# A change to a kernel

A Trainium2 kernel in Tile. Each change is traced through the code before it is run; then its result is given, and at the end why.

## The inputs

From the reference program:

~~~python
D_MODEL = 1024
BATCH = 1
SEQ = 512
DEPTH = 2
PLE_DIM = 256
Q_BLOCK = 128
RNN_WIDTH = 512
RNN_BLOCKS = 8
CONV_WIDTH = 4
LRU_C = 8.0
DSA_HEADS = 8
DSA_HEAD_DIM = 64
IDX_HEADS = 4
IDX_DIM = 64
DSA_TOPK_MAX = 256
MLA_HEADS = 16
MLA_Q_LORA = 512
MLA_KV_LORA = 256
MLA_NOPE = 64
MLA_ROPE = 32
MLA_V = 64
ROPE_BASE = 10000.0
D_FF = 4 * D_MODEL
DN_ALPHA = (2 * DEPTH) ** 0.25
DN_BETA = (8 * DEPTH) ** -0.25
LN_EPS = 1e-5
RMS_EPS = 1e-6
N_EVEN = (DEPTH + 1) // 2
N_ODD = DEPTH // 2
EVEN_SPLITS = (RNN_WIDTH, RNN_WIDTH, DSA_HEADS * DSA_HEAD_DIM, DSA_HEAD_DIM, DSA_HEAD_DIM,
               IDX_HEADS * IDX_DIM, IDX_DIM, IDX_HEADS)
EVEN_IN = sum(EVEN_SPLITS)
EVEN_MIX = RNN_WIDTH + DSA_HEADS * DSA_HEAD_DIM
MLA_DOWN = MLA_Q_LORA + MLA_KV_LORA + MLA_ROPE
MLA_MIX = MLA_HEADS * MLA_V
CTX_LEN = 256
GRID_W = 64
BLOCK = 128
WINDOW = 128
EPS = 1e-6
N_MOD = 6
D_FF_2 = 4 * D_MODEL
A_HEADS = 4
A_HEAD_DIM = D_MODEL // 8
A_WIDTH = A_HEADS * A_HEAD_DIM
B_HEADS = 8
def setup_inputs(seed=0):
    out = dict(first_inputs(seed))
    for name, value in second_inputs(seed + 1).items():
        if name != "x":
            out[name + "_2"] = value
    return out
def setup_inputs(seed=0):
    import zlib
    import numpy as np
    out = dict(_drawn_inputs(seed))
    spreads = {}
    factors = {'hy_conv_b': 6.707,
     'hy_ga_b': 8.0,
     'hy_gx_b': 8.0,
     'mla_q_norm': 8.0,
     'mla_kv_norm': 8.0,
     'norm1_g_2': 3.348,
     'mlstm_norm_g_2': 8.0,
     'swa_q_norm_g_2': 8.0,
     'swa_k_norm_g_2': 8.0,
     'swa_sink_2': 8.0,
     'c_q_norm_g_2': 8.0,
     'c_k_norm_g_2': 8.0}
    for name, (base, spread) in spreads.items():
        noise = np.random.default_rng([zlib.crc32(name.encode()), seed]).standard_normal(out[name].shape)
        drawn = base * np.exp(spread * noise) if base else spread * noise
        out[name] = __import__('jax').numpy.asarray(drawn.astype(out[name].dtype))
    for name, factor in factors.items():
        out[name] = (out[name] * factor).astype(out[name].dtype)
    return out
~~~

## The kernel

This version passes the check below. Parts that the changes do not touch are left out, as marked.

~~~python
import math
from contextlib import ExitStack, contextmanager
import concourse.bass as bass
import concourse.tile as tile
from concourse import mybir
from concourse._compat import with_exitstack
F32 = mybir.dt.float32
F32R = mybir.dt.float32r
BF = mybir.dt.bfloat16
AF = mybir.ActivationFunctionType
ALU = mybir.AluOpType
PSUM = bass.MemoryType.PSUM
P = 128
D = 1024
S = 512
NT = 4
# ... lines 17 to 21 left out
class Net:
    def __init__(self, ctx, tc, a):
        self.tc, self.nc, self.a = tc, tc.nc, a
# ... lines 25 to 36 stand in the diff
    def const(self, shape, dt=F32, name="c"):
        return self.cp.tile(shape, dt, name=self.nm(name))
    def raw(self, shape):
        return self.rawp.tile(shape, F32, tag="raw", name=self.nm("raw"))
    def wt(self, shape):
        return self.wtp.tile(shape, F32R, tag="wt", name=self.nm("wt"))
    def xrow(self):
        return self.xp.tile([P, D], F32, tag="x", name=self.nm("x"))
    def act(self, shape, dt=F32R):
        return self.actp.tile(list(shape), dt, tag="act", name=self.nm("act"))
    def sm(self, shape, dt=F32, tag="s", bufs=8):
        return self.smp.tile(list(shape), dt, tag=tag, name=self.nm("sm"), bufs=bufs)
    def ps(self, tag, shape=(P, 512)):
        pool, bufs = self.pst[tag]
        return pool.tile(list(shape), F32, tag=tag, name=self.nm(tag), bufs=bufs)
    @contextmanager
    def psum(self, **bufs):
        old = dict(self.pst)
        with self.tc.tile_pool(name=self.nm("ps"), bufs=1, space=PSUM) as p:
# ... lines 56 to 64 stand in the diff
    def split(self, hi, lo, src, scale=None):
        nc = self.nc
        if scale is None:
            nc.scalar.copy(hi, src)
            nc.vector.tensor_tensor(lo, src, hi.bitcast(F32), op=ALU.subtract)
# ... lines 70 to 85 stand in the diff
            self.nc.tensor.matmul(ps, lhsT=l, rhs=r, start=(i == 0), stop=(i == len(seq) - 1))
    def kview(self, w):
        return w.rearrange("(k p) n -> p k n", p=P)
    def bcast(self, t, vec):
        self.nc.sync.dma_start(t, bass.AP(tensor=vec.tensor, offset=vec.offset, ap=[[0, P], [1, vec.shape[0]]]))
        return t
    def new_xT(self, T=S, nk=8):
        return [[self.act([P, 4, T]) for _ in range(nk // 4)] for _ in range(2)]
    def xk(self, xT, k):
        return xT[0][k // 4][:, k % 4, :], xT[1][k // 4][:, k % 4, :]
    def to_T(self, row, xT, t, nk=8, c0=0):
        nc = self.nc
        for g in range(nk // 4):
            ps = self.ps("tp", [P, 4, P])
# ... lines 100 to 107 left out
    def layer_norm(self, row, g, b):
        nc = self.nc
        st = self.sm([P, 2, 6], tag="st", bufs=4)
# ... lines 111 to 114 left out
        rs = self.sm([P, 1])
        self.rsqrt(rs, mv[:, 1:2], 1.0, 1e-5)
# ... lines 117 to 143 stand in the diff
        nh = DFF // 512
        def up(c):
            hid = [self.act([P, 4, T]) for _ in range(2)]
            def ev(base):
                def f(i, ps):
                    r = tmp("r", [P, T], 2)
                    nc.scalar.activation(r, ps, AF.Relu)
                    nc.scalar.activation(hid[0][:, base + i, :], r, AF.Square)
                    q = tmp("q", [P, T], 2)
                    nc.vector.tensor_tensor(q, r, r, op=ALU.mult)
                    nc.vector.tensor_tensor(hid[1][:, base + i, :], q, hid[0][:, base + i, :].bitcast(F32), op=ALU.subtract)
                return f
            for s in range(2):
                c0 = c * 512 + s * 256
                self.lin_fm([w1v[:, :, c0:c0 + 256]], xT, T, ev(2 * s))
# ... lines 159 to 169 stand in the diff
            hid = up(c)
            if prev is not None:
                down(c - 1, prev)
            prev = hid
# ... lines 174 to 182 stand in the diff
    def setup(self):
        nc, a = self.nc, self.a
        self.ident = self.const([P, P], name="ident")
        nc.sync.dma_start(self.ident, a["c_ident"])
# ... lines 187 to 191 left out
        nc.vector.tensor_copy(self.identb, self.ident)
        nc.vector.tensor_copy(self.trib, self.tri)
# ... lines 194 to 199 stand in the diff
            rows.append(r)
        for i in range(2):
            xT = self.new_xT()
            for t in range(NT):
                self.to_T(rows[t], xT, t)
            if i == 0:
                mixT = self.hybrid(xT)
                w_out = a["hy_w_out"][0]
            else:
                mixT = self.mla(xT)
                w_out = a["mla_w_out"][0]
            with self.scope("post") as tmp:
                self.post(i, rows, mixT, w_out, tmp)
        return rows
# ... lines 214 to 220 stand in the diff
            nc.vector.scalar_tensor_tensor(z, z, ALPHA, ps, op0=ALU.mult, op1=ALU.add)
            if h == 1:
                self.layer_norm(rows[t], g1, b1)
                self.to_T(rows[t], hT, t)
        self.lin_tm(w_out, mixT, NT, ev)
        def evg(h, t, ps):
# ... lines 227 to 233 stand in the diff
        g2, b2 = (self.bcast(tmp(n[-1], [P, D]), a[n][i]) for n in ("ln2_g", "ln2_b"))
        def acc(h, t, ps, c):
            z = rows[t][:, h * 512:(h + 1) * 512]
            nc.vector.tensor_tensor(z, z, ps, op=ALU.add)
# ... lines 238 to 262 stand in the diff
        w = lambda c0, c1: wv[:, :, c0:c1]
        mixT = [[None, None], [None, None]]
        with self.scope("hy") as base:
            kk = base("kk")
            v = base("v", [P, NT, 64])
            iw = base("iw", [P, NT, 4])
            with self.scope("idx") as tmp:
# ... lines 270 to 272 left out
                def ev(i, ps):
                    nc.scalar.copy(ikk[0:64, :], ps[0:64])
                    nc.vector.tensor_copy(ikk[64:128, :], ps[0:64])
                    nc.scalar.copy(iwT, ps[64:68])
                self.lin_fm([w(1920, 1988)], xT, S, ev, tiles=[(0, 68)])
                pw = self.ps("tp", [P, NT, 4])
# ... lines 279 to 285 left out
                def ev(i, ps):
                    nc.scalar.copy(kk[0:64, :], ps[0:64])
                    nc.vector.tensor_copy(kk[64:128, :], ps[0:64])
                    nc.scalar.copy(vT, ps[64:128])
                self.lin_fm([w(1536, 1664)], xT, S, ev)
                pv = self.ps("tp", [P, NT, 64])
# ... lines 292 to 309 left out
    def select(self, t, iq, ikk, iw, base, tmp):
        nc = self.nc
        W = (t + 1) * P
        sc = tmp("sc", bufs=2)[:, :W]
        for h in range(4):
# ... lines 315 to 318 left out
            if h == 0:
                nc.vector.tensor_scalar(sc, ps[:, :W], 0.0, iw[:, t, 0:1], op0=ALU.max, op1=ALU.mult)
            else:
                r = tmp("r")
# ... lines 323 to 328 stand in the diff
            nc.vector.match_replace(sc, m8, sc, SENT)
        d = self.dm(t, base)
        nc.vector.tensor_scalar(sc, sc, 0.5 * SENT, BIG, op0=ALU.is_gt, op1=ALU.mult)
        nc.vector.tensor_tensor(d[:, :W], d[:, :W], sc, op=ALU.add)
# ... lines 333 to 339 left out
    def dsa(self, t, q, kk, v, d, mixT, tmp):
        nc = self.nc
        W = (t + 1) * P
        pt = [tmp(f"pt{e}", [P, NT, 4, P]) for e in range(2)]
        for h in range(8):
# ... lines 345 to 349 left out
            nc.scalar.activation(dh[:, :W], d[:, :W], AF.Copy, scale=2.0 ** -(h + 1))
            mn = self.sm([P, 1])
            nl = tmp("nl", bufs=3)
            nc.vector.tensor_tensor_reduce(out=nl[:, :W], in0=ps[:, :W], in1=dh[:, :W], scale=1.0, scalar=3e38,
                                           op0=ALU.add, op1=ALU.min, accum_out=mn)
            self.softmax_neg(nl[:, :W], nl[:, :W], mn)
            pp = self.ps("tp", [P, NT, P])
# ... lines 357 to 362 stand in the diff
                nc.tensor.matmul(po[par * 64:par * 64 + 64], lhsT=v[:, kb, :], rhs=pt[par][:, kb],
                                 start=(kb == 0), stop=(kb == t))
        sl = slice(t * P, (t + 1) * P)
        self.split(mixT[0][1][:, :, sl], mixT[1][1][:, :, sl], po)
    def rg_lru(self, w, xT, mixT, tmp):
        nc, a = self.nc, self.a
        pr = tmp("pr", [32, P])
# ... lines 370 to 372 left out
        pp = self.ps("tp", [P, 32])
# ... lines 374 to 390 left out
        for c in range(2):
            def ev(i, ps):
                f = 2 * c + i
                xr, y = un[:, f, :], xc[:, f, :]
                nc.scalar.copy(xr, ps)
                nc.vector.tensor_scalar(y, xr, pm[:, 12 + f:13 + f], pm[:, 16 + f:17 + f], op0=ALU.mult, op1=ALU.add)
                for j in range(3):
                    d = 3 - j
                    nc.vector.scalar_tensor_tensor(y[:, d:], xr[:, :S - d], pm[:, 4 * j + f:4 * j + f + 1], y[:, d:],
                                                   op0=ALU.mult, op1=ALU.add)
            self.lin_fm([w(c * 256, c * 256 + 256)], xT, S, ev)
        for f in range(4):
            pa, px = self.ps("mm"), self.ps("mm")
            nc.tensor.matmul(pa, lhsT=bd[0][:, f, :], rhs=xc[:, f, :], start=True, stop=True)
            nc.tensor.matmul(px, lhsT=bd[1][:, f, :], rhs=xc[:, f, :], start=True, stop=True)
            r, t, q = tmp("r"), tmp("t"), tmp("q")
            nc.scalar.activation(r, pa, AF.Tanh, scale=0.5, bias=hb[:, f:f + 1])
# ... lines 408 to 413 stand in the diff
            nc.vector.scalar_tensor_tensor(xc[:, f, :], r, 1.0, xc[:, f, :], op0=ALU.add, op1=ALU.mult)
        for f in range(4):
            nc.scalar.activation(un[:, f, :], un[:, f, :], AF.Sqrt, scale=-0.25)
# ... lines 417 to 419 left out
        for c in range(2):
            def ev(i, ps):
                f = 2 * c + i
                y, u = tmp("r"), tmp("q")
                nc.scalar.copy(y, ps)
                nc.scalar.activation(u, ps, AF.Square)
                nc.vector.tensor_scalar(u, u, 0.044715, 1.0, op0=ALU.mult, op1=ALU.add)
                nc.vector.tensor_tensor(u, u, y, op=ALU.mult)
                nc.scalar.activation(u, u, AF.Tanh, scale=GELU_C)
                nc.vector.scalar_tensor_tensor(u, u, 1.0, y, op0=ALU.add, op1=ALU.mult)
                nc.vector.scalar_tensor_tensor(av[:, f, :], u, 0.5, xc[:, f, :], op0=ALU.mult, op1=ALU.mult)
# ... lines 431 to 440 left out
        nc.scalar.activation(e, e, AF.Exp, scale=-1.0)
# ... lines 442 to 452 left out
    def mla(self, xT):
        nc, a = self.nc, self.a
        with self.scope("mla") as base:
            cqT = self.new_xT(nk=4)
            ck = self.act([P, 2, 2, S])
            ckT = (ck[:, 0], ck[:, 1])
            krT = base("krT", [32, S])
            with self.scope("down") as tmp:
                self.mla_down(xT, cqT, ckT, krT, tmp)
            ukv, uq = self.kview(a["mla_w_ukv"]), self.kview(a["mla_w_uq"])
            mixT = self.new_xT()
            with self.scope("att") as tmp:
                rc, sw = tmp("rc", [P, 2, S]), tmp("sw", [P, P])
# ... lines 466 to 472 stand in the diff
        return mixT
    def mla_down(self, xT, cqT, ckT, krT, tmp):
        nc, a = self.nc, self.a
        gn = tmp("gn", [P, 768])
        self.bcast(gn[:, 0:512], a["mla_q_norm"][0])
        self.bcast(gn[:, 512:768], a["mla_kv_norm"][0])
        cs = tmp("cs", [P, NT, 32])
        nc.gpsimd.dma_start(cs, a["c_mcs"].rearrange("t p c -> p t c"))
        def ev(h, t, ps):
            ms, rs = self.sm([P, 1]), self.sm([P, 1])
            n = 512 if h == 0 else 256
            y = tmp("y", bufs=3)
            nc.scalar.activation(y[:, :n], ps[:, :n], AF.Square, accum_out=ms)
            self.rsqrt(rs, ms, 1.0 / n, 1e-6)
            nc.vector.scalar_tensor_tensor(y[:, :n], ps[:, :n], rs[:, 0:1], gn[:, 512 * h:512 * h + n],
                                           op0=ALU.mult, op1=ALU.mult)
            if h == 0:
                self.to_T(y, cqT, t, nk=4)
                return
            kx, tm = self.sm([P, 32], tag="kx"), self.sm([P, 32], tag="kx")
            nc.vector.tensor_copy(kx, ps[:, 256:288])
            o1, o2 = y[:, 256:272], y[:, 272:288]
            co, si = cs[:, t, 0:16], cs[:, t, 16:32]
            nc.vector.tensor_tensor(o1, kx[:, 0:16], co, op=ALU.mult)
            nc.vector.tensor_tensor(tm[:, 0:16], kx[:, 16:32], si, op=ALU.mult)
            nc.vector.tensor_tensor(o1, o1, tm[:, 0:16], op=ALU.subtract)
            nc.vector.tensor_tensor(o2, kx[:, 16:32], co, op=ALU.mult)
            nc.vector.tensor_tensor(tm[:, 16:32], kx[:, 0:16], si, op=ALU.mult)
            nc.vector.tensor_tensor(o2, o2, tm[:, 16:32], op=ALU.add)
            pt = self.ps("tp", [P, 3, P])
            sl = slice(t * P, (t + 1) * P)
            for j in range(2):
                nc.tensor.transpose(pt[:, j, :], y[:, j * P:(j + 1) * P], self.ident)
            nc.tensor.transpose(pt[0:32, 2, :], y[:, 256:288], self.ident)
            self.split(ckT[0][:, :, sl], ckT[1][:, :, sl], pt[:, 0:2, :])
            nc.scalar.copy(krT[:, sl], pt[0:32, 2, :])
        self.lin_tm(a["mla_w_down"][0], xT, NT, ev, cols=((0, 512), (512, 800)))
# ... lines 510 to 522 stand in the diff
            if i < 2:
                for e in range(2):
                    nc.scalar.activation(q[i][0:64, e, :], ps[e * 64:e * 64 + 64], AF.Copy, scale=sc)
                return
            qr, q2 = base("qr"), base("q2")
            nc.scalar.activation(qr, ps, AF.Copy, scale=sc)
            p2 = self.ps("mm")
            nc.tensor.matmul(p2, lhsT=sw, rhs=qr, start=True, stop=True)
            nc.vector.tensor_tensor(q2, p2, rc[:, 1, :], op=ALU.mult)
            nc.vector.tensor_tensor(qr, qr, rc[:, 0, :], op=ALU.mult)
            for j in range(4):
                nc.vector.tensor_tensor(q[j // 2][64:96, j % 2, :], qr[32 * j:32 * j + 32], q2[32 * j:32 * j + 32],
                                        op=ALU.add)
        self.lin_fm([uq[:, :, g * 384:(g + 1) * 384]], cqT, S, ev)
# ... lines 537 to 548 stand in the diff
            for e in range(2):
                ps = self.ps("s")
                nc.tensor.matmul(ps[:, :W], lhsT=q[0:96, e, t * P:W], rhs=kk[0:96, e, :W], start=True, stop=False)
                nc.tensor.matmul(ps[:, t * P:W], lhsT=self.identb, rhs=self.trib, start=False, stop=True)
                mn, nl = self.sm([P, 1]), tmp("nl", bufs=3)
                nc.vector.tensor_reduce(mn, ps[:, :W], axis=mybir.AxisListType.X, op=ALU.min)
                self.softmax_neg(nl[:, :W], ps[:, :W], mn)
                pp = self.ps("tp", [P, NT, P])
                for kb in range(t + 1):
                    nc.tensor.transpose(pp[:, kb, :], nl[:, kb * P:(kb + 1) * P], self.ident)
                pt = tmp("pt", [P, NT, P], 3)
                nc.scalar.copy(pt[:, :t + 1, :], pp[:, :t + 1, :])
                pts.append(pt)
            for kb in range(t + 1):
                for e in range(2):
# ... lines 564 to 616 stand in the diff
        return t
    def modulate(self, rows, mod, v, i, xT, tmp):
        nc = self.nc
        sh, g = self.mod_row(tmp("sh", [P, D]), mod, v, i), self.mod_row(tmp("g", [P, D]), mod, v, i + 1)
        for t, r in enumerate(rows):
            h = tmp("h", [P, D], 2)
# ... lines 623 to 628 left out
    def gated_out(self, rows, w, mixT, mod, v, tmp):
        nc = self.nc
        gt = self.mod_row(tmp("gate", [P, D]), mod, v, 2)
        def ev(h, t, ps):
            sl = slice(h * 512, (h + 1) * 512)
            y = tmp("y", bufs=2)
            nc.vector.tensor_tensor(y, ps, gt[:, sl], op=ALU.mult)
            nc.vector.tensor_tensor(rows[t][:, sl], rows[t][:, sl], y, op=ALU.add)
        self.lin_tm(w, mixT, len(rows), ev)
    def gated_mlp(self, l, rows, mod, v):
        nc, a = self.nc, self.a
        n = len(rows)
        hT = self.new_xT(T=n * P)
        with self.scope("mod") as tmp:
            self.modulate(rows, mod, v, 3, hT, tmp)
        with self.scope("mlp") as tmp:
            gt = self.mod_row(tmp("gate", [P, D]), mod, v, 5)
            ys = [tmp("ys", [P, D], n) for _ in range(n)]
            def acc(h, t, ps, c):
                sl = slice(h * 512, (h + 1) * 512)
                y = ys[t][:, sl]
                if c == 0:
                    nc.scalar.copy(y, ps)
                else:
                    nc.vector.tensor_tensor(y, y, ps, op=ALU.add)
                if c == DFF // 512 - 1:
                    nc.vector.tensor_tensor(y, y, gt[:, sl], op=ALU.mult)
                    nc.vector.tensor_tensor(rows[t][:, sl], rows[t][:, sl], y, op=ALU.add)
# ... lines 657 to 665 stand in the diff
                    for t in range(2):
                        r = cx("c", [P, D], 2)
                        nc.sync.dma_start(r, a["ctx_2"][0, t * P:(t + 1) * P, :])
                        crow.append(r)
                    st = self.ab_layer(crow, mods[0], 1, None, keep)
                    self.gated_mlp(0, crow, mods[0], 1)
                    kv = self.c_keys_ctx(crow, mods[1], keep)
# ... lines 673 to 676 left out
    def ab_layer(self, rows, mod, v, st, keep):
        nc, a = self.nc, self.a
        n = len(rows)
        T = n * P
        ctx = st is None
        hT = self.new_xT(T=T)
        with self.scope("mod") as tmp:
            self.modulate(rows, mod, v, 0, hT, tmp)
        wv = self.kview(a["ab_w_in_2"][0])
        halves = lambda c0, c1: [[wv[:, g:g + 4, x:y] for x, y in zip(c0, c1)] for g in (0, 4)]
# ... lines 687 to 690 left out
        k0 = 0 if ctx else 2
        qbT, og = self.act([P, 4, T], F32), self.act([P, n, 512], F32)
        if True:
            with self.scope("ml") as ml:
# ... lines 695 to 697 left out
                with self.scope("qkv") as tmp:
# ... lines 699 to 702 left out
                    self.bcast(gbias, a["ab_gate_b_2"][0])
                    rope = None
# ... lines 705 to 711 stand in the diff
                                       rope and rope[:, t], tmp)
                        pt = self.ps("tp", [P, P])
                        nc.tensor.transpose(pt, y, self.ident)
# ... lines 715 to 721 stand in the diff
                        for j in range(4):
                            nc.tensor.transpose(pt[:, j, :], y[:, j].rearrange("p k d -> p (k d)"), self.ident)
# ... lines 724 to 735 stand in the diff
                qaT, kaT = self.act([P, 4, T], F32), self.act([P, 4, T], F32)
                for c in range(2):
                    self.lin_fm([wv[:, :, c * 256:c * 256 + 256]], hT, T,
                                lambda i, ps: nc.scalar.copy(qaT[:, 2 * c + i, :], ps))
                for c in range(2):
                    def ev_ka(i, ps):
                        f = 2 * c + i
                        nc.scalar.activation(kaT[:, f, :], ps, AF.Copy, scale=128 ** -0.5)
                        pt = self.ps("tp", [P, n, P])
                        for t in range(n):
                            nc.tensor.transpose(pt[:, t, :], kaT[:, f, t * P:(t + 1) * P], self.ident)
                        nc.scalar.copy(ktok[:, :, f * P:(f + 1) * P], pt)
                    self.lin_fm([wv[:, :, 512 + c * 256:768 + c * 256]], hT, T, ev_ka)
                mixT = self.new_xT(T=T)
                with self.scope("rec") as tmp, self.psum(qk=1, mb=1, ab=2):
                    self.mlstm(qaT, kaT, ktok, va, og, tk, n, st, ctx, mixT, tmp)
            with self.scope("swa") as tmp, self.psum(s2=2):
                self.swa(qbT, st, n, ctx, mixT, tmp)
# ... lines 754 to 771 stand in the diff
        sq, ms, rs = tmp("sq", bufs=2)[:, :n], self.sm([P, nh], tag="ms"), self.sm([P, nh], tag="ms")
        v = lambda x: x.rearrange("p (h d) -> p h d", d=d)
# ... lines 774 to 776 left out
        y = tmp("ny", bufs=2)[:, :n]
        nc.vector.tensor_tensor(v(y), v(ps), rs[:, :, None].to_broadcast([P, nh, d]), op=ALU.mult)
        gb = g[:, None, :].to_broadcast([P, nh, d])
        split = lambda x: x if len(out.shape) == 3 else x.rearrange("p (k j) d -> p k j d", k=2)
# ... lines 781 to 791 left out
        nc.vector.tensor_tensor(out, split(v(y)), split(v(z)), op=ALU.add)
    def gates(self, gt, n, st, ml):
        nc, a = self.nc, self.a
        T = n * P
        keep = {"g": ml("g_f", [P, n, 5, 36]), "b": ml("g_b", [P, n, 5, 4]), "cw": ml("cw", [P, 8, n])}
        with self.scope("gates") as tmp:
# ... lines 798 to 813 left out
                ps = self.ps("mm", [36, T])
# ... lines 815 to 825 left out
            for c in range(n):
                sl = slice(c * P, (c + 1) * P)
# ... lines 828 to 831 left out
            for c in range(n):
                sl = slice(c * P, (c + 1) * P)
# ... lines 834 to 839 left out
            for c in range(n):
                sl = slice(c * P, (c + 1) * P)
# ... lines 842 to 850 left out
            pc = self.ps("tp", [P, 8, n])
# ... lines 852 to 854 left out
                pt = self.ps("tp", [P, 5, 36])
# ... lines 856 to 858 left out
            pb = self.ps("tp", [P, n, 5, 4])
# ... lines 860 to 867 left out
    def mlstm(self, qaT, kaT, ktok, va, og, tk, n, st, ctx, mixT, tmp):
        nc, a = self.nc, self.a
        T = n * P
# ... lines 871 to 873 left out
        G, M, W, EM, IW = range(5)
        for h in range(4):
            qk = self.ps("qk", [P, T])
            for c in range(n):
                sl = slice(c * P, (c + 1) * P)
# ... lines 879 to 882 left out
            for d in range(2):
# ... lines 884 to 895 left out
                for s in range(n):
                    c = s if d == 0 else n - 1 - s
                    sl = slice(c * P, (c + 1) * P)
# ... lines 899 to 941 left out
            pt = self.ps("tp", [P, n, P])
# ... lines 943 to 945 left out
    def swa(self, qbT, st, n, ctx, mixT, tmp):
# ... lines 947 to 953 left out
        for t in range(n):
            if ctx:
                pieces, m0 = [(0, 256)], 0
            elif t == 0:
                pieces, m0 = [(256, 512), (0, 256)], 384
            else:
# ... lines 960 to 966 stand in the diff
                for j in range(4):
# ... lines 968 to 970 left out
                    for k0, k1 in pieces:
                        while k0 < k1:
                            w = min(k1 - k0, 512 - x % 512)
                            nc.tensor.matmul(ps[:, x:x + w], lhsT=qbT[o, j, t * P:(t + 1) * P], rhs=K[o, k0:k0 + w],
                                             start=True, stop=True)
                            x, k0 = x + w, k0 + w
# ... lines 977 to 986 left out
                for i, k in enumerate(keys):
                    pp = self.ps("tp", [P, 4, P])
# ... lines 989 to 991 left out
                    nc.scalar.copy(pt, pp)
                    nc.tensor.matmul(po[o], lhsT=V[:, k // P, o], rhs=pt, start=(i == 0), stop=(i == len(keys) - 1))
            sl = slice(t * P, (t + 1) * P)
            self.split(mixT[0][1][:, :, sl], mixT[1][1][:, :, sl], po)
    def c_keys(self, rows, hT, tmp, kT, vv, rope):
        nc, a = self.nc, self.a
# ... lines 998 to 1004 stand in the diff
            for j in range(2):
                nc.tensor.transpose(pt[:, j, :], y[:, j * P:(j + 1) * P], self.ident)
            sl = slice(t * P, (t + 1) * P)
            self.split(kT[0][:, :, sl], kT[1][:, :, sl], pt)
            self.split(vv[0][:, t, :], vv[1][:, t, :], ps[:, 256:512])
        self.lin_tmp([[wv[:, g:g + 4, 1024:1536]] for g in (0, 4)], hT, len(rows), ev)
    def c_keys_ctx(self, rows, mod, keep):
        kT = [keep(f"ck{i}", [P, 2, 256], dt=F32R) for i in range(2)]
        vv = [keep(f"cv{i}", [P, 2, 256], dt=F32R) for i in range(2)]
        hT = self.new_xT(T=256)
# ... lines 1015 to 1019 left out
    def c_layer(self, rows, mod, kv):
        nc, a = self.nc, self.a
        hT = self.new_xT()
        with self.scope("mod") as tmp:
            self.modulate(rows, mod, 0, 0, hT, tmp)
        with self.scope("c") as base:
            kl = ([base(f"lk{i}", [P, 2, S], dt=F32R) for i in range(2)],
                  [base(f"lv{i}", [P, NT, 256], dt=F32R) for i in range(2)])
            with self.scope("cq") as tmp:
                rope = tmp("rope", [P, NT, 2, P])
                nc.gpsimd.dma_start(rope, a["c_rope128"])
                self.c_keys(rows, hT, tmp, *kl, rope)
                gq = tmp("gq", [P, P])
                self.bcast(gq, a["c_q_norm_g_2"][0])
                nc.vector.tensor_scalar(gq, gq, -(128 ** -0.5), None, op0=ALU.mult)
# ... lines 1035 to 1041 stand in the diff
                        for j in range(4):
                            nc.tensor.transpose(pt[:, j, :], y[:, j * P:(j + 1) * P], self.ident)
                        sl = slice(t * P, (t + 1) * P)
                        self.split(qT[0][h][:, :, sl], qT[1][h][:, :, sl], pt)
                    self.lin_tmp([[wv[:, g:g + 4, h * 512:(h + 1) * 512]] for g in (0, 4)], hT, NT, ev)
            mixT = self.new_xT()
            with self.scope("cat") as tmp, self.psum(s2=2):
# ... lines 1049 to 1053 left out
    def c_attend(self, t, k, qT, kc, kl, mixT, tmp):
        nc = self.nc
        sl = slice(t * P, (t + 1) * P)
        ps_ = []
        for j in range(4):
            ps = self.ps("s2", [P, 1024])
            qh, ql = qT[0][k][:, j, sl], qT[1][k][:, j, sl]
            for x, kT in ((0, kl[0]), (512, kc[0])):
                self.mm3(ps[:, x:x + kT[0].shape[2]], [(qh, ql, kT[0][:, k, :], kT[1][:, k, :])])
            p, mn = tmp("p", [P, 768], 5), self.sm([P, 1])
# ... lines 1064 to 1070 stand in the diff
                nc.tensor.transpose(pp[:, j, :], ps_[j][:, i * P:(i + 1) * P], self.ident)
            ph, pl = tmp("ph", bufs=2, dt=F32R), tmp("pl", bufs=2, dt=F32R)
            self.split(ph, pl, pp.rearrange("p j q -> p (j q)"))
            vh, vl = (x[:, i % NT, k * P:(k + 1) * P] for x in (kl[1] if i < NT else kc[1]))
            for m, (l, r) in enumerate(((vh, ph), (vh, pl), (vl, ph))):
                nc.tensor.matmul(po, lhsT=l, rhs=r, start=(i == 0 and m == 0), stop=(i == 5 and m == 2))
        self.split(mixT[0][k][:, :, sl], mixT[1][k][:, :, sl], po.rearrange("p (j q) -> p j q", j=4))
# ... lines 1078 to 1139 left out
~~~

## The check

Each version is built for the chip and then run in the instruction-level simulator with its race detector on. The run must end, and the outputs must be finite and agree with the reference within bounds. A version can fail by a data race, a semaphore race, a deadlock, NaN or inf, wrong values, a read of memory that it has not written, or a refusal by the build. The simulator fills memory that was never written with NaN and refuses most reads of bytes that still belong to an earlier tile. Tile gives a tile its slot at its first write; tiles of one tag take their slots in the order in which the code first writes them, while other ready work may be reordered; a deadlock over slots is found when the kernel is built.

## Change 1, to the kernel above

~~~diff
--- before.py
+++ after.py
@@ -25,12 +25,14 @@
         pool = lambda **k: ctx.enter_context(tc.tile_pool(**k))
         self.cp = pool(name="const", bufs=1)
         self.rawp = pool(name="raw", bufs=2)
-        self.wtp = pool(name="wt", bufs=6)
+        self.wtp = pool(name="wt", bufs=10)
         self.xp = pool(name="x", bufs=4)
         self.actp = pool(name="act", bufs=8)
         self.smp = pool(name="sm", bufs=4)
         self.n = 0
         self.pst = {}
+        self.bg = []
+        self.dram = ctx.enter_context(tc.tile_pool(name="dram", bufs=1, space=bass.MemoryType.DRAM))
     def nm(self, s):
         self.n += 1
         return f"{s}_{self.n}"
@@ -56,9 +58,17 @@
             self.pst.update({k: (p, b) for k, b in bufs.items()})
             yield
         self.pst = old
+    def tick(self, n=1):
+        while n > 0 and self.bg:
+            n -= 1
+            if next(self.bg[0], None) is None:
+                self.bg.pop(0)
+    def drain(self):
+        while self.bg:
+            self.tick()
     @contextmanager
-    def scope(self, name):
-        with self.tc.tile_pool(name=self.nm(name), bufs=1) as p:
+    def scope(self, name, side="left"):
+        with self.tc.tile_pool(name=self.nm(name), bufs=1, side=side) as p:
             def tile_(tag, shape=(P, 512), bufs=1, dt=F32):
                 return p.tile(list(shape), dt, tag=tag, name=self.nm(tag), bufs=bufs)
             yield tile_
@@ -70,16 +80,33 @@
         else:
             nc.scalar.activation(hi, src, AF.Copy, scale=scale)
             nc.vector.scalar_tensor_tensor(lo, src, scale, hi.bitcast(F32), op0=ALU.mult, op1=ALU.subtract)
-    def weight(self, pieces):
+    def weight(self, pieces, cuts=()):
         k = pieces[0].shape[1]
         n = sum(p.shape[2] for p in pieces)
-        r, hi, lo = self.raw([P, k, n]), self.wt([P, k, n]), self.wt([P, k, n])
+        r = self.raw([P, k, n])
         c = 0
         for p in pieces:
             self.nc.sync.dma_start(r[:, :, c:c + p.shape[2]], p)
             c += p.shape[2]
-        self.split(hi, lo, r)
-        return hi, lo
+        parts = []
+        if cuts or k * n <= 1024:
+            e = [0, *cuts, n]
+            for c0, c1 in zip(e, e[1:]):
+                parts.append((0, k, c0, c1))
+        else:
+            parts = [(0, k // 2, 0, n), (k // 2, k, 0, n)]
+        held = []
+        for k0, k1, c0, c1 in parts:
+            hi, lo = self.wt([P, k1 - k0, c1 - c0]), self.wt([P, k1 - k0, c1 - c0])
+            self.split(hi, lo, r[:, k0:k1, c0:c1])
+            held.append((k0, k1, c0, c1, hi, lo))
+        def at(kk, x0, x1):
+            for k0, k1, c0, c1, hi, lo in held:
+                if k0 <= kk < k1 and c0 <= x0 and x1 <= c1:
+                    return hi[:, kk - k0, x0 - c0:x1 - c0], lo[:, kk - k0, x0 - c0:x1 - c0]
+            raise IndexError((kk, x0, x1))
+        at.shape = (k, n)
+        return at
     def mm3(self, ps, terms):
         seq = [(a, b) for a, _, b, _ in terms] + [(a, b) for a, _, _, b in terms] + [(a, b) for _, a, b, _ in terms]
         for i, (l, r) in enumerate(seq):
@@ -117,27 +144,29 @@
         nc.vector.scalar_tensor_tensor(row, row, mv[:, 0:1], g, op0=ALU.subtract, op1=ALU.mult)
         nc.vector.scalar_tensor_tensor(row, row, rs[:, 0:1], b, op0=ALU.mult, op1=ALU.add)
     def lin_fm(self, pieces, xT, T, evac, tiles=None):
-        hi, lo = self.weight(pieces)
-        nk = hi.shape[1]
-        n = hi.shape[2]
+        nk, n = pieces[0].shape[1], sum(p.shape[2] for p in pieces)
         tiles = tiles or [(c, P) for c in range(0, n, P)]
-        for i, (c, w) in enumerate(tiles):
+        w = self.weight(pieces, [c for c, _ in tiles[1:] if c % (1024 // nk) == 0])
+        for i, (c, m) in enumerate(tiles):
             ps = self.ps("mm", [P, T])
-            self.mm3(ps[:w], [(hi[:, k, c:c + w], lo[:, k, c:c + w], *self.xk(xT, k)) for k in range(nk)])
+            self.mm3(ps[:m], [(*w(k, c, c + m), *self.xk(xT, k)) for k in range(nk)])
             evac(i, ps)
+    def lin_tmp(self, groups, xT, nt, evac):
+        ws = [self.weight(p) for p in groups]
+        n = ws[0].shape[1]
+        for t in range(nt):
+            ps = self.ps("mm", [P, n])
+            sl = slice(t * P, (t + 1) * P)
+            terms = []
+            for k in range(4 * len(ws)):
+                xh, xl = self.xk(xT, k)
+                terms.append((xh[:, sl], xl[:, sl], *ws[k // 4](k % 4, 0, n)))
+            self.mm3(ps, terms)
+            evac(t, ps)
     def lin_tm(self, w, xT, nt, evac, nk=8, cols=((0, 512), (512, 1024))):
         wv = self.kview(w)
         for h, (c0, c1) in enumerate(cols):
-            ws = [self.weight([wv[:, g:g + 4, c0:c1]]) for g in range(0, nk, 4)]
-            for t in range(nt):
-                ps = self.ps("mm", [P, c1 - c0])
-                terms = []
-                for k in range(nk):
-                    xh, xl = self.xk(xT, k)
-                    terms.append((xh[:, t * P:(t + 1) * P], xl[:, t * P:(t + 1) * P],
-                                  ws[k // 4][0][:, k % 4, :], ws[k // 4][1][:, k % 4, :]))
-                self.mm3(ps, terms)
-                evac(h, t, ps)
+            self.lin_tmp([[wv[:, g:g + 4, c0:c1]] for g in range(0, nk, 4)], xT, nt, lambda t, ps: evac(h, t, ps))
     def mlp(self, w1, w2, xT, T, acc, tmp):
         nc = self.nc
         w1v, w2v = self.kview(w1), self.kview(w2)
@@ -159,11 +188,11 @@
             return hid
         def down(c, hid):
             for h in range(2):
-                hi, lo = self.weight([w2v[:, c * 4:c * 4 + 4, h * 512:(h + 1) * 512]])
+                w = self.weight([w2v[:, c * 4:c * 4 + 4, h * 512:(h + 1) * 512]])
                 for t in range(T // P):
                     ps = self.ps("mm")
                     self.mm3(ps, [(hid[0][:, k, t * P:(t + 1) * P], hid[1][:, k, t * P:(t + 1) * P],
-                                   hi[:, k, :], lo[:, k, :]) for k in range(4)])
+                                   *w(k, 0, 512)) for k in range(4)])
                     acc(h, t, ps, c)
         prev = None
         for c in range(nh):
@@ -174,9 +203,10 @@
         down(nh - 1, prev)
     def run(self, out):
         self.setup()
-        with self.psum(mm=3, s=2, tp=2, po=1):
+        with self.psum(mm=2, s=2, tp=2, po=1, ad=1):
             rows = self.first_block()
-        with self.psum(mm=2, tp=1, po=1):
+            self.drain()
+        with self.psum(mm=2, tp=2):
             self.second_block(rows)
         for t, r in enumerate(rows):
             self.nc.sync.dma_start(out[0, t * P:(t + 1) * P, :], r)
@@ -194,6 +224,7 @@
     def first_block(self):
         nc, a = self.nc, self.a
         rows = []
+        self.bg.append(self.ada_all())
         for t in range(NT):
             r = self.xrow()
             nc.sync.dma_start(r, a["x"][0, t * P:(t + 1) * P, :])
@@ -214,7 +245,8 @@
     def post(self, i, rows, mixT, w_out, tmp):
         nc, a = self.nc, self.a
         g1, b1 = (self.bcast(tmp(n[-1], [P, D]), a[n][i]) for n in ("ln1_g", "ln1_b"))
-        pp = self.ple_proj(i, tmp)
+        pTs = [self.ple_in(i, t, tmp) for t in range(NT)]
+        wp = self.weight([self.kview(a["ple_w_proj"][i])])
         hT = self.new_xT()
         def ev(h, t, ps):
             z = rows[t][:, h * 512:(h + 1) * 512]
@@ -227,7 +259,9 @@
             sl = slice(h * 512, (h + 1) * 512)
             th = tmp("th", bufs=2)
             nc.scalar.activation(th, ps, AF.Tanh, scale=0.5)
-            nc.vector.scalar_tensor_tensor(th, th, 1.0, pp[t][:, sl], op0=ALU.add, op1=ALU.mult)
+            pp = self.ps("mm")
+            self.mm3(pp, [(pTs[t][0][:, k, :], pTs[t][1][:, k, :], *wp(k, h * 512, h * 512 + 512)) for k in range(2)])
+            nc.vector.scalar_tensor_tensor(th, th, 1.0, pp, op0=ALU.add, op1=ALU.mult)
             z = rows[t][:, sl]
             nc.vector.scalar_tensor_tensor(z, z, ALPHA, th, op0=ALU.mult, op1=ALU.add)
         self.lin_tm(a["ple_w_gate"][i], hT, NT, evg)
@@ -238,25 +272,16 @@
             if c == DFF // 512 - 1 and h == 1:
                 self.layer_norm(rows[t], g2, b2)
         self.mlp(a["mlp_w1"][i], a["mlp_w2"][i], hT, S, acc, tmp)
-    def ple_proj(self, i, tmp):
-        nc, a = self.nc, self.a
-        pT = [tmp("pT", [P, 2, S], 2, F32R) for _ in range(2)]
-        for t in range(NT):
-            pr = tmp("pr", [P, 256], 2)
-            nc.sync.dma_start(pr, a["p"][i, 0, t * P:(t + 1) * P, :])
-            ps = self.ps("tp", [P, 2, P])
-            for j in range(2):
-                nc.tensor.transpose(ps[:, j, :], pr[:, j * P:(j + 1) * P], self.ident)
-            self.split(pT[0][:, :, t * P:(t + 1) * P], pT[1][:, :, t * P:(t + 1) * P], ps, scale=0.5)
-        hi, lo = self.weight([self.kview(a["ple_w_proj"][i])])
-        out = [tmp("pp", [P, D], 4) for _ in range(NT)]
-        for t in range(NT):
-            for h in range(2):
-                ps = self.ps("mm")
-                self.mm3(ps, [(pT[0][:, k, t * P:(t + 1) * P], pT[1][:, k, t * P:(t + 1) * P],
-                               hi[:, k, h * 512:(h + 1) * 512], lo[:, k, h * 512:(h + 1) * 512]) for k in range(2)])
-                nc.scalar.copy(out[t][:, h * 512:(h + 1) * 512], ps)
-        return out
+    def ple_in(self, i, t, tmp):
+        nc, a = self.nc, self.a
+        pr = tmp("pr", [P, 256])
+        nc.sync.dma_start(pr, a["p"][i, 0, t * P:(t + 1) * P, :])
+        ps = self.ps("tp", [P, 2, P])
+        for j in range(2):
+            nc.tensor.transpose(ps[:, j, :], pr[:, j * P:(j + 1) * P], self.ident)
+        pT = [tmp("pT", [P, 2, P], 8, F32R) for _ in range(2)]
+        self.split(pT[0], pT[1], ps, scale=0.5)
+        return pT
     def hybrid(self, xT):
         nc, a = self.nc, self.a
         wv = self.kview(a["hy_w_in"][0])
@@ -323,6 +348,7 @@
                 nc.scalar.activation(r[:, :W], ps[:, :W], AF.Relu)
                 nc.vector.scalar_tensor_tensor(sc, r[:, :W], iw[:, t, h:h + 1], sc, op0=ALU.mult, op1=ALU.add)
         nc.vector.tensor_tensor(sc[:, t * P:], sc[:, t * P:], self.tri, op=ALU.subtract)
+        self.tick(3)
         for _ in range(16):
             m8 = self.sm([P, 8], tag="m8")
             nc.vector.max(m8, sc)
@@ -357,6 +383,7 @@
             for kb in range(t + 1):
                 nc.tensor.transpose(pp[:, kb, :], nl[:, kb * P:(kb + 1) * P], self.ident)
             nc.scalar.copy(pt[h % 2][:, :t + 1, h // 2, :], pp[:, :t + 1, :])
+        self.tick(3)
         po = self.ps("po", [P, 4, P])
         for kb in range(t + 1):
             for par in range(2):
@@ -408,6 +435,7 @@
             nc.scalar.activation(av[:, f, :], r, AF.Exp, scale=c8h[:, f:f + 1], bias=c8h[:, f:f + 1])
             nc.scalar.activation(t, r, AF.Tanh, scale=c8h[:, f:f + 1], bias=c8h[:, f:f + 1])
             nc.scalar.activation(q, av[:, f, :], AF.Square)
+            self.tick(3)
             nc.vector.scalar_tensor_tensor(un[:, f, :], q, 1.0, t, op0=ALU.add, op1=ALU.mult)
             r = tmp("r")
             nc.scalar.activation(r, px, AF.Tanh, scale=0.5, bias=hb[:, 4 + f:5 + f])
@@ -466,7 +494,7 @@
                 nc.gpsimd.dma_start(rc, a["c_mrope"])
                 nc.gpsimd.dma_start(sw, a["c_swap"])
                 for g in range(4):
-                    q, kk = ([tmp(n, [P, 2, S], 3) for _ in range(2)] for n in "qk")
+                    q, kk = ([tmp(n, [P, 2, S], 2) for _ in range(2)] for n in "qk")
                     vr = self.mla_group(g, q, kk, ukv, uq, cqT, ckT, krT, rc, sw, tmp)
                     for i in range(2):
                         self.mla_pair(2 * g + i, q[i], kk[i], [vr[:, t, i * P:(i + 1) * P] for t in range(NT)], mixT, tmp)
@@ -510,13 +538,12 @@
     def mla_group(self, g, q, kk, ukv, uq, cqT, ckT, krT, rc, sw, base):
         nc = self.nc
         sc = -(96 ** -0.5)
-        wh, wl = self.weight([ukv[:, :, g * 512:(g + 1) * 512]])
+        w = self.weight([ukv[:, :, g * 512:(g + 1) * 512]])
         vr = base("v", [P, NT, 256], 2)
         for i in range(2):
             nc.gpsimd.dma_start(kk[i][64:96], krT[:, None, :].to_broadcast([32, 2, S]))
             ps = self.ps("mm")
-            cl = slice(i * P, (i + 1) * P)
-            self.mm3(ps, [(wh[:, k, cl], wl[:, k, cl], ckT[0][:, k, :], ckT[1][:, k, :]) for k in range(2)])
+            self.mm3(ps, [(*w(k, i * P, i * P + P), ckT[0][:, k, :], ckT[1][:, k, :]) for k in range(2)])
             for e in range(2):
                 nc.scalar.copy(kk[i][0:64, e, :], ps[e * 64:e * 64 + 64])
         def ev(i, ps):
@@ -537,12 +564,13 @@
         for t in range(NT):
             ps = self.ps("mm", [P, 256])
             sl = slice(t * P, (t + 1) * P)
-            self.mm3(ps, [(ckT[0][:, k, sl], ckT[1][:, k, sl], wh[:, k, 256:512], wl[:, k, 256:512]) for k in range(2)])
+            self.mm3(ps, [(ckT[0][:, k, sl], ckT[1][:, k, sl], *w(k, 256, 512)) for k in range(2)])
             nc.scalar.copy(vr[:, t, :], ps)
         return vr
     def mla_pair(self, j, q, kk, v, mixT, tmp):
         nc = self.nc
         po = self.ps("po")
+        self.tick(3)
         for t in range(NT):
             W = (t + 1) * P
             pts = []
@@ -564,53 +592,57 @@
                     nc.tensor.matmul(po[e * 64:e * 64 + 64, t * P:W], lhsT=v[kb][:, e * 64:e * 64 + 64],
                                      rhs=pts[e][:, kb, :], start=(kb == 0), stop=(kb == t))
         self.split(mixT[0][j // 4][:, j % 4, :], mixT[1][j // 4][:, j % 4, :], po)
-    def ada(self, tmp, dram):
+    def ada_start(self, tmp):
         nc, a = self.nc, self.a
         cr = tmp("cr", [16, P])
         nc.gpsimd.dma_start(cr[0:8], a["c_2"][0].rearrange("(k p) -> k p", p=P))
         nc.gpsimd.dma_start(cr[8:16], a["c_ctx_2"].rearrange("(k p) -> k p", p=P))
         pc = self.ps("tp", [P, 16])
         nc.tensor.transpose(pc, cr, self.ident[0:16, 0:16])
-        cx, th, sc = tmp("cx", [P, 16]), tmp("th", [P, 16]), tmp("sc", [P, 8, 2])
+        cx, th, sc = tmp("cx", [P, 16]), tmp("th", [P, 16]), tmp("sc", [P, 8, 32])
+        nc.gpsimd.memset(sc, 0.0)
         nc.scalar.copy(cx, pc)
         nc.scalar.activation(th, cx, AF.Tanh, scale=0.5)
         nc.vector.tensor_scalar(th, th, 1.0, 0.5, op0=ALU.add, op1=ALU.mult)
         for v in range(2):
             nc.vector.tensor_tensor(sc[:, :, v], th[:, 8 * v:8 * v + 8], cx[:, 8 * v:8 * v + 8], op=ALU.mult)
-        out = []
-        for l in range(2):
-            wv = self.kview(a["ada_w_2"][l])
-            md, bi, gn = (tmp(n, [P, 12, P]) for n in ("md", "bi", "gn"))
-            md_dram = dram.tile([2, 12, 4, P], F32, name=self.nm("mod"))
-            for x in (md, bi, gn):
-                nc.gpsimd.memset(x, 0.0)
-            bv = a["ada_b_2"][l].rearrange("(c j n) -> j c n", j=4, n=P)
+        return sc
+    def ada_all(self):
+        md = [self.dram.tile([2, 12, 4, P], F32, name=self.nm("mod")) for _ in range(2)]
+        self.mods = [m.rearrange("v c j n -> v (c j n)") for m in md]
+        with self.scope("ada", "right") as tmp:
+            sc = self.ada_start(tmp)
+            yield True
+            for l in range(2):
+                yield from self.ada(l, sc, md[l], tmp)
+    def ada(self, l, sc, md_dram, tmp):
+        nc, a = self.nc, self.a
+        wv = self.kview(a["ada_w_2"][l])
+        def rows(tag, v, c):
+            t = tmp(tag, [P, P], 2)
+            nc.gpsimd.dma_start(t, bass.AP(tensor=v.tensor, offset=v.offset + c * 512, ap=[[P, 4], [0, 32], [1, P]]))
+            return t
+        gain = {2: ("norm1_g_2", 0), 3: ("norm1_g_2", 1), 8: ("norm2_g_2", 0), 9: ("norm2_g_2", 1)}
+        for c in range(12):
+            bi = rows("bi", a["ada_b_2"][l], c)
+            ps = self.ps("ad", [P, P])
+            for k0 in range(0, 8, 2):
+                r = tmp("raw", [P, 2, 512], 3)
+                nc.sync.dma_start(r, wv[:, k0:k0 + 2, c * 512:(c + 1) * 512])
+                for k in range(2):
+                    for j in range(4):
+                        nc.tensor.matmul(ps[32 * j:32 * j + 32], lhsT=sc[:, k0 + k, :], rhs=r[:, k, j * P:(j + 1) * P],
+                                         start=(k0 + k == 0), stop=(k0 + k == 7))
+                if k0 == 2:
+                    yield True
+            md = tmp("md", [P, P], 2)
+            nc.vector.tensor_tensor(md, ps, bi, op=ALU.add)
+            if c in gain:
+                n, x = gain[c]
+                nc.vector.scalar_tensor_tensor(md, md, 1.0, rows("gn", a[n][l], x), op0=ALU.add, op1=ALU.mult)
             for j in range(4):
-                for v in range(2):
-                    nc.gpsimd.dma_start(bi[32 * j + v:32 * j + v + 1], bv[j:j + 1])
-                    for c, n in ((2, "norm1_g_2"), (8, "norm2_g_2")):
-                        nc.gpsimd.dma_start(gn[32 * j + v:32 * j + v + 1, c:c + 2],
-                                            a[n][l].rearrange("(c j n) -> j c n", j=4, n=P)[j:j + 1])
-            for c in range(12):
-                ps = self.ps("mm", [P, P])
-                for kh in range(2):
-                    r = self.raw([P, 4, 512])
-                    nc.sync.dma_start(r, wv[:, 4 * kh:4 * kh + 4, c * 512:(c + 1) * 512])
-                    for k in range(4):
-                        for j in range(4):
-                            nc.tensor.matmul(ps[32 * j:32 * j + 2], lhsT=sc[:, 4 * kh + k, :],
-                                             rhs=r[:, k, j * P:(j + 1) * P], start=(kh + k == 0),
-                                             stop=(kh == 1 and k == 3))
-                for j in range(4):
-                    sl = slice(32 * j, 32 * j + 2)
-                    nc.vector.tensor_tensor(md[sl, c, :], ps[sl], bi[sl, c, :], op=ALU.add)
-            for c in (2, 8):
-                nc.vector.scalar_tensor_tensor(md[:, c:c + 2], md[:, c:c + 2], 1.0, gn[:, c:c + 2],
-                                               op0=ALU.add, op1=ALU.mult)
-            for j in range(4):
-                nc.gpsimd.dma_start(md_dram[:, :, j, :], md[32 * j:32 * j + 2])
-            out.append(md_dram.rearrange("v c j n -> v (c j n)"))
-        return out
+                nc.gpsimd.dma_start(md_dram[:, c, j, :], md[32 * j:32 * j + 2])
+            yield True
     def mod_row(self, t, mod, v, i):
         src = mod[v, i * D:(i + 1) * D]
         self.nc.gpsimd.dma_start(t, bass.AP(tensor=src.tensor, offset=src.offset, ap=[[0, P], [1, D]]))
@@ -657,9 +689,8 @@
             self.mlp(a["mlp_w1_2"][l], a["mlp_w2_2"][l], hT, n * P, acc, tmp)
     def second_block(self, rows):
         nc, a = self.nc, self.a
-        with self.tc.tile_pool(name="dram", bufs=1, space=bass.MemoryType.DRAM) as dram:
-            with self.scope("ada") as tmp:
-                mods = self.ada(tmp, dram)
+        mods = self.mods
+        if True:
             with self.scope("ckv") as keep:
                 with self.scope("cx") as cx:
                     crow = []
@@ -705,7 +736,7 @@
                     if not ctx:
                         rope = tmp("rope", [P, NT, 2, 64])
                         nc.gpsimd.dma_start(rope, a["c_rope64"])
-                    def ev_gk(h, t, ps):
+                    def ev_gk(t, ps):
                         nc.vector.tensor_tensor(gt[:, t, :], ps[:, 0:16], gbias, op=ALU.add)
                         y = tmp("ky", [P, P], 2)
                         self.head_norm(y.rearrange("p (h d) -> p h d", d=64), ps[:, 16:144], 2, 64, ngk,
@@ -715,7 +746,7 @@
                         nc.scalar.copy(st["k"][:, (k0 + t) * P:(k0 + t + 1) * P], pt)
                         nc.scalar.copy(st["v"][:, k0 + t, :], ps[:, 144:272])
                     self.lin_tmp(halves((2048, 2576), (2064, 2832)), hT, n, ev_gk)
-                    def ev_qb(h, t, ps):
+                    def ev_qb(t, ps):
                         y = tmp("qy", [P, 4, 2, 64], 2)
                         self.head_norm(y.rearrange("p j k d -> p k j d"), ps, 8, 64, ngq, rope and rope[:, t], tmp)
                         pt = self.ps("tp", [P, 4, P])
@@ -724,12 +755,12 @@
                         nc.scalar.copy(qbT[:, :, t * P:(t + 1) * P], pt)
                     self.lin_tmp(halves((2064,), (2576,)), hT, n, ev_qb)
                 tk = self.gates(gt, n, st, ml)
-                self.lin_tmp(halves((1024,), (1536,)), hT, n, lambda h, t, ps: nc.scalar.copy(
+                self.lin_tmp(halves((1024,), (1536,)), hT, n, lambda t, ps: nc.scalar.copy(
                     va[:, t, :, 0:128], ps.rearrange("p (h d) -> p h d", d=P)))
                 gh = ml("gh")
                 self.bcast(gh, a["mlstm_norm_g_2"][0])
                 nc.vector.tensor_scalar(gh, gh, 0.5, None, op0=ALU.mult)
-                def ev_og(h, t, ps):
+                def ev_og(t, ps):
                     nc.scalar.activation(og[:, t, :], ps, AF.Tanh, scale=0.5)
                     nc.vector.scalar_tensor_tensor(og[:, t, :], og[:, t, :], 1.0, gh, op0=ALU.add, op1=ALU.mult)
                 self.lin_tmp(halves((1536,), (2048,)), hT, n, ev_og)
@@ -754,18 +785,6 @@
         with self.scope("out") as tmp:
             self.gated_out(rows, a["ab_w_out_2"], mixT, mod, v, tmp)
         return st
-    def lin_tmp(self, halves, xT, nt, evac):
-        ws = [self.weight(p) for p in halves]
-        w = ws[0][0].shape[2]
-        for t in range(nt):
-            ps = self.ps("mm", [P, w])
-            terms = []
-            for k in range(4 * len(ws)):
-                xh, xl = self.xk(xT, k)
-                terms.append((xh[:, t * P:(t + 1) * P], xl[:, t * P:(t + 1) * P],
-                              ws[k // 4][0][:, k % 4, :], ws[k // 4][1][:, k % 4, :]))
-            self.mm3(ps, terms)
-            evac(0, t, ps)
     def head_norm(self, out, ps, nh, d, g, rope, tmp, eps=1e-6):
         nc = self.nc
         n = nh * d
@@ -960,7 +979,7 @@
                 pieces, m0 = [(0, 256), (256 + (t - 1) * P, min(768, 256 + (t + 2) * P))], 0
             keys = [k for p in pieces for k in range(p[0], p[1], P)]
             W = len(keys) * P
-            po = self.ps("po", [P, 4, P])
+            po = self.ps("mm", [P, 4, P])
             for kv in range(2):
                 o = slice(kv * 64, kv * 64 + 64)
                 ps_ = []
@@ -998,7 +1017,7 @@
         wv = self.kview(a["c_w_in_2"][0])
         gk = tmp("gk", [P, P])
         self.bcast(gk, a["c_k_norm_g_2"][0])
-        def ev(h, t, ps):
+        def ev(t, ps):
             y = tmp("ky", [P, 256], 2)
             self.head_norm(y.rearrange("p (h d) -> p h d", d=P), ps[:, 0:256], 2, P, gk, rope and rope[:, t], tmp)
             pt = self.ps("tp", [P, 2, P])
@@ -1035,7 +1054,7 @@
                 wv = self.kview(a["c_w_in_2"][0])
                 qT = self.new_xT()
                 for h in range(2):
-                    def ev(_, t, ps):
+                    def ev(t, ps):
                         y = tmp("qy", bufs=2)
                         self.head_norm(y.rearrange("p (h d) -> p h d", d=P), ps, 4, P, gq, rope[:, t], tmp)
                         pt = self.ps("tp", [P, 4, P])
@@ -1064,7 +1083,7 @@
             nc.vector.tensor_reduce(mn, ps[:, :768], axis=mybir.AxisListType.X, op=ALU.min)
             self.softmax_neg(p, ps[:, :768], mn)
             ps_.append(p)
-        po = self.ps("po")
+        po = self.ps("mm")
         for i in range(6):
             pp = self.ps("tp", [P, 4, P])
             for j in range(4):
~~~

### Trace

1. Hunks in order.
   - `__init__`: `wt` goes from 6 to 10 slots; adds list `bg` and a DRAM pool.
   - `tick`, `drain`, and `scope(side)`: a generator queue and a pool side.
   - `weight`: one raw tile, then several `hi`/`lo` pairs (tag `wt`) and a lookup `at`.
   - `lin_fm`, `lin_tmp`, `lin_tm`, `down`: use the lookup.
   - `run`: PSUM pools become `mm=2, s=2, tp=2, po=1, ad=1`, then `mm=2, tp=2`.
   - `post`, `ple_in`: the PLE projection moves into `evg`; its weight is made earlier.
   - `select`, `dsa`, `rg_lru`, `mla_pair`: `tick(3)` calls.
   - `mla`: tags `q` and `k` go from 3 to 2 buffers. `mla_group`: lookup.
   - `ada_start`, `ada_all`, `ada`: background generator, bank `ad`, right-side pool.
   - `second_block` and evacuators: `self.mods`, fewer arguments; `po` becomes `mm` in `swa` and `c_attend`.

2. Sizes in `weight`. A part holds at most 1024 elements, or 4 KiB per partition.
   - `lin_fm` with nk=8 and n=256 cuts where `c % 128 == 0`, giving two 8x128 parts.
   - `uq` with nk=4 and n=384 cuts at 256, giving 4x256 and 4x128.
   - A `[P,4,512]` group has 2048 elements, so `(0, 2)` and `(2, 4)` of 1024 each.
   - `ukv` has 2x512 = 1024 and stays one part.
   - The `wt` pool is 10 x 4 KiB against 6 x 8 KiB, so it shrinks.
   - Lookups: `w(k, c, c + m)` stays inside one cut, because at nk=4 the tile at 128 lies in 0..256. `at` finds every range asked for.

3. PSUM banks. First block: 2+2+2+1+1 = 8. Second block: 4 fixed, plus `qk=1, mb=1, ab=2` = 8, or plus `s2=2` of two banks each = 8. That matches the eight banks the Trainium skill gives in its PSUM page. Whether the unprinted part of `mlstm` names `po` is not shown.

4. Does the ada matmul group keep its sums? Each `ps[32 * j:32 * j + 32]` is its own 32-partition quadrant, and `start=(k0 + k == 0)` is true once per quadrant. Under the Trainium skill's PSUM page a first matmul clears bits over a bank and the quadrants it writes, so j=1 does not clear j=0. `sc` is zeroed by `nc.gpsimd.memset(sc, 0.0)` before columns 0 and 1 are written, so all 32 stationary columns hold data and every partition of `ps` is written before `md` reads it.

5. Gain rows. c=2 and c=3 take `norm1_g_2` at offsets 0 and 512; c=8 and c=9 take `norm2_g_2`. `modulate` reads chunk `i + 1`, which is 1 and 4, that is columns 1024 and 4096, or c=2 and c=8. These agree. The bias AP `[[P, 4], [0, 32], [1, P]]` gives 4x32x128 = 16384 elements for a 128x128 tile. How the builder matches three dims to two is not shown.

6. Does the generator finish before its results are read? Yields: 1 + 2x12x2 = 49. Whatever the ticks leave, `self.drain()` exhausts inside the PSUM scope that owns `ad`. `mod_row` reads `self.mods` only in the second block, after every `md_dram` write is traced. The two DRAM tiles carry distinct names like the `const` tiles, and they do not fold onto one slot. The right-side pool opens inside nested left scopes and closes later, but sits on its own side.

7. `mm` with two slots inside `evg`: gate `ps` takes one, `th` reads it, `pp` takes the other, and `scalar_tensor_tensor` reads `pp`. The next `ps` reuses the first, whose reader `nc.scalar.activation(th, ps, ...)` does not depend on any later tile. No cycle arises there. Tag `pT` has 8 buffers for 4x2 live tiles.

8. `q`/`k` at 2 buffers: each group makes two of each, and group g+1's first write waits for group g's last matmul in `mla_pair`, which needs nothing from g+1. This only serializes.

9. How long does the PLE weight now live? `post` runs `wp = self.weight([self.kview(a["ple_w_proj"][i])])` before anything else that uses `wt`. Its shape is k=2 (PLE_DIM 256) by n=1024. `cuts` is empty and k*n = 2048 > 1024, so `parts` is `(0, 1, 0, 1024)` and `(1, 2, 0, 1024)`. Each writes a `hi` and a `lo`: four `wt` tiles. Their readers are the `wp(k, h * 512, h * 512 + 512)` terms in `evg`, the last at h=1, t=3 of `self.lin_tm(a["ple_w_gate"][i], hT, NT, evg)`. Four slots stay held until then.

10. What must run meanwhile? `self.lin_tm(w_out, mixT, NT, ev)` comes first. EVEN_MIX = 512 + 512 = 1024, so nk=8. For h=0, `lin_tmp` executes `ws = [self.weight(p) for p in groups]` for two `[P,4,512]` groups. Each group has two parts and four tiles, so eight in all. Assume every earlier `wt` tile has been released:
    - slots 1-4: `wp`;
    - slots 5-8: group 0, parts 0 and 1;
    - slots 9-10: group 1, part 0, `hi` and `lo`;
    - eleventh tile: group 1, part 1, `hi`, with no slot left.

11. Can one of the ten be freed first?
    - A group 0 tile is read by the matmuls of all four t, including t=3.
    - The t=0 sequence in `mm3` begins with the high-by-high terms for k=0..7. Terms k=6 and k=7 read group 1, part 1, `hi`, the eleventh tile.
    - So t=0 cannot complete its accumulation. `mm` has two slots: t=2 needs t=0's slot, and t=3 needs t=1's, which is stuck on the same tile.
    - Thus neither group 0's tiles nor group 1's first part is released.
    - `wp` is released only after `evg`, which needs `hT`. `hT` is written in `ev` by `self.to_T(rows[t], hT, t)` at h == 1, after all h=0 matmuls and eight further weight tiles.

12. Could reordering help? Tiles of one tag are first written in code order, so `wp` precedes `w_out`'s tiles. Moving other ready work cannot reduce 4 + 8 = 12 simultaneously live tiles below 10. The older code read its PLE weight inside `ple_proj` before `w_out`, so the long hold is new.

13. Elsewhere in `wt`: `lin_tmp`, in `lin_tm` or called directly, needs eight, `down` four, `lin_fm` four, and `mla_group`'s `ukv` two plus four for `uq`. Each fits ten. The overload is confined to `post`.

14. Weighing. The PLE hold is met on every schedule, at i=0, and it is a closed wait: the eleventh tile waits on `wp` or `w_out` readers, and those wait on the eleventh tile. The bias AP form in step 5 is the only other doubt and nothing printed decides it. The forecast is that the build finds a slot deadlock on `wt`.

Verdict before the run: it deadlocks (chance of passing: 4 in 100).

### Result

The version deadlocked.

~~~text
DeadlockException: Deadlock detected!
Tile raw_629_2678 (needed by I-2679, InstDMACopy from kernel.py::89) is waiting for a slot of tag 'raw' of pool 'raw' (bufs=2); all of that tag's slots are held by raw_615_2554, raw_624_2668.
Tile wt_618_2560 (needed by I-2562, InstTensorCopy from kernel.py::78) is waiting for a slot of tag 'wt' of pool 'wt' (bufs=10); all of that tag's slots are held by wt_602_2532, wt_603_2533, wt_604_2536, wt_605_2537, wt_611_2546, wt_612_2547, wt_613_2550, wt_614_2551, wt_616_2556, wt_617_2557.
Tile mm_622_2616 (needed by I-2617, InstMatmult from kernel.py::113) is waiting for a slot of tag 'mm' of pool 'ps_6' (bufs=2); all of that tag's slots are held by mm_620_2564, mm_621_2590.
Tile g_706_3220 (needed by I-3221, InstDMACopy from kernel.py::117) is waiting for a slot of tag 'g' of pool 'post_582' (bufs=1); all of that tag's slots are held by g_583_2490.
Tile b_707_3222 (needed by I-3223, InstDMACopy from kernel.py::117) is waiting for a slot of tag 'b' of pool 'post_582' (bufs=1); all of that tag's slots are held by b_584_2492.
If the tiles on a line above must be live at the same time, raise bufs= for their tag or give some of them another tag.
  line 1155, in kernel: with tile.TileContext(nc) as tc:
~~~

## Trying a fix

Steps 9 to 12 found this fault. The ten holders are `wt_602` to `wt_605` (`wp`), `wt_611` to `wt_614` (group 0) and `wt_616`, `wt_617`; `wt_618` is the eleventh. The `raw`, `mm`, `g` and `b` lines follow from it. A repair must hold at most two PLE tiles beside eight.

~~~diff
--- before.py
+++ after.py
@@ -247,5 +247,5 @@
         g1, b1 = (self.bcast(tmp(n[-1], [P, D]), a[n][i]) for n in ("ln1_g", "ln1_b"))
         pTs = [self.ple_in(i, t, tmp) for t in range(NT)]
-        wp = self.weight([self.kview(a["ple_w_proj"][i])])
+        wpv, wps = self.kview(a["ple_w_proj"][i]), []
         hT = self.new_xT()
         def ev(h, t, ps):
@@ -258,8 +258,10 @@
         def evg(h, t, ps):
             sl = slice(h * 512, (h + 1) * 512)
+            if t == 0:
+                wps.append(self.weight([wpv[:, :, sl]]))
             th = tmp("th", bufs=2)
             nc.scalar.activation(th, ps, AF.Tanh, scale=0.5)
             pp = self.ps("mm")
-            self.mm3(pp, [(pTs[t][0][:, k, :], pTs[t][1][:, k, :], *wp(k, h * 512, h * 512 + 512)) for k in range(2)])
+            self.mm3(pp, [(pTs[t][0][:, k, :], pTs[t][1][:, k, :], *wps[h](k, 0, 512)) for k in range(2)])
             nc.vector.scalar_tensor_tensor(th, th, 1.0, pp, op0=ALU.add, op1=ALU.mult)
             z = rows[t][:, sl]
~~~

`w_out` now meets no PLE tile. Each half of the gate holds eight `wt` tiles, and its 2 x 512 PLE piece is one part of two, so exactly ten suffice. The next half waits only on matmuls already fed. No pool grows. The fit is exact but closed by no cycle. What remains is a fault that the deadlock hid, such as one in the ticked work. Chance of passing: 79 in 100.

The patched version passed the check.

The pass confirms the cause: with at most two PLE tiles beside a gate half's eight, ten slots suffice, with no pool enlarged. The patch cures the fault for the check; it was not run on a chip. "A repair must hold at most two PLE tiles beside eight" is too strong: the message also offers another tag, and twelve slots would do by count, though whether they fit in SBUF was not counted. Given up is the PLE weight's load ahead of `w_out`; it now comes in two halves.

## Why change 1 failed

The rule is in the code and the message: tiles live together under one tag must not exceed its `bufs`. Before the change, `ple_proj` finished reading its weight before `w_out`'s weights were needed, and carried only the results in `pp` to `evg`. Its two large `wt` tiles could therefore be released first, and four for `w_out` fitted the six slots.

On a chip. The build stops while the instructions are being ordered, so no program exists and nothing reaches a chip.

The trace in hindsight. Steps 9 to 11 decided it and hold: four held tiles, eight wanted, the eleventh without a slot. Step 12's sum of twelve holds too.

Recounted: 49 yields, and eight banks in each block as far as the printed lines go.

Step 3 left `mlstm` open as unprinted, so step 14's "the only other doubt" is false. Step 8 overstates its wait: a `k` slot is free once the first pair's last matmul that reads that tile has run, not only after the group's last matmul; its conclusion that no cycle arises stands. Step 5's bias access pattern and step 6's distinct DRAM names and right-side pool rested on unseen builder behaviour. The patched version keeps those lines and passes, so the check accepts them; the failing run alone does not settle them.

To carry over. When a change moves a tile's last reader past later tiles of the same tag, splits a tile into several, or changes `bufs`, add up the tiles that must be live together, here counting each `hi` and `lo` part, and compare with `bufs`.
